# A change to a kernel

A Trainium2 kernel in raw Bass. Each change is traced through the code before it is run; then its result is given, and at the end why.

## The inputs

From the reference program:

~~~python
D_MODEL = 1024
BATCH = 1
SEQ = 512
DEPTH = 1
MIX_DIM = D_MODEL
RWKV_HEADS = 8
RWKV_HEAD_DIM = 64
RWKV_DIM = RWKV_HEADS * RWKV_HEAD_DIM
LORA_W = 64
LORA_A = 64
LORA_G = 128
DIFF_HEADS = 4
DIFF_HEAD_DIM = 64
DIFF_DIM = DIFF_HEADS * 2 * DIFF_HEAD_DIM
RWKV_COLS = 3 * RWKV_DIM + LORA_W + LORA_A + LORA_G
DIFF_COLS = 3 * DIFF_DIM
IN_COLS = RWKV_COLS + DIFF_COLS
Q_BLOCK = 128
D_FF = 2816
CONV_WIDTH = 3
DECAY_SCALE = math.exp(-0.5)
RWKV_LN_EPS = 64e-5
NORM_EPS = 1e-6
SUBLN_EPS = 1e-5
NEG_INF = -1e30
D_CONV = D_MODEL // 2
D_POOL = D_MODEL // 2
D_SC = D_MODEL // 2
CONV_A_K = 31
SC_K = 3
POOL_WINDOWS = (2, 4, 8, 16)
N_POOL_GROUPS = len(POOL_WINDOWS)
POOL_GROUP_DIM = D_POOL // N_POOL_GROUPS
POOL_OUT_DIM = D_MODEL // N_POOL_GROUPS
MAX_WINDOW = max(POOL_WINDOWS)
N_BRANCH = 3
PROJ_SPLITS = (D_CONV, 2 * D_CONV, 2 * D_CONV + D_POOL, 2 * D_CONV + D_POOL + D_SC,
               2 * D_CONV + D_POOL + 2 * D_SC, 2 * D_CONV + D_POOL + 3 * D_SC)
def setup_inputs(seed=0):
    out = dict(first_inputs(seed))
    for name, value in second_inputs(seed + 1).items():
        if name != "x":
            out[name + "_2"] = value
    return out
def setup_inputs(seed=0):
    import zlib
    import numpy as np
    out = dict(_drawn_inputs(seed))
    spreads = {}
    factors = {'k_k': 6.963,
     'ln_x_b': 4.177,
     'lambda_q1': 5.401,
     'conv_b': 2.723,
     'norm_mix_g_2': 3.634,
     'conv_a_b_2': 21.926,
     'ln_a_g_2': 34.076,
     'ln_a_b_2': 30.727,
     'pool_scale_2': 7.391,
     'norm_x_g_2': 8.0,
     'norm_mem_g_2': 8.0,
     'norm_ffn_g_2': 4.288,
     'b_rg_2': 29.867,
     'b_re_2': 49.485,
     'norm_f_g_2': 7.901}
    for name, (base, spread) in spreads.items():
        noise = np.random.default_rng([zlib.crc32(name.encode()), seed]).standard_normal(out[name].shape)
        drawn = base * np.exp(spread * noise) if base else spread * noise
        out[name] = __import__('jax').numpy.asarray(drawn.astype(out[name].dtype))
    for name, factor in factors.items():
        out[name] = (out[name] * factor).astype(out[name].dtype)
    return out
~~~

## The kernel

This version passes the check below. Parts that the changes do not touch are left out, as marked.

~~~python
import math
from contextlib import ExitStack
import concourse.bass as bass
from concourse import mybir
F32 = mybir.dt.float32
F32R = mybir.dt.float32r
ALU = mybir.AluOpType
ACT = mybir.ActivationFunctionType
AX = mybir.AxisListType
P = 128
D = 1024
S = 512
KT = D // P
TT = S // P
# ... lines 15 to 19 left out
DECAY_SCALE = math.exp(-0.5)
LAM_INIT = 0.8 - 0.6 * math.exp(-0.3 * 0)
# ... lines 22 to 24 left out
RING = 4
# ... lines 26 to 38 left out
NBLK, NTILE = _b, _t
# ... lines 40 to 49 left out
PCOLS = [("ln_attn_pre", 8), ("mu", 14), ("w_decay0", 4), ("w_iclr0", 4), ("k_k", 4), ("k_a", 4), ("r_k", 4),
# ... lines 51 to 53 left out
         ("w_router", KT * 20), ("b_router", 20), ("lam", 4 * HD)]
CCOLS = [("ident", P), ("ones", P), ("blk", P), ("eps", 8), ("alibi", S), ("mask_nr", 2 * HD), ("mask_lv", LEVELS * HD),
         ("reset", S), ("spare", S), ("id64", HD), ("invcnt", 4 * POOL_PAD), ("rank", 4),
         ("upto", P), ("count", P), ("token", 2 * TT), ("base", 16)]
# ... lines 58 to 66 stand in the diff
        out[name] = (at, w)
        at += w
    return out, at
PO, NPAR = offsets(PCOLS)
CO, NCST = offsets(CCOLS)
def build(nc, xT, memT, wstream, params, consts, lora, poolw, normf, out):
    with ExitStack() as ctx:
# ... lines 74 to 76 left out
        KB = 1024
        def at(name, shape, offset, dt=F32):
            assert offset + 4 * math.prod(shape) <= nc.sbuf_usable_end, name
            return nc.alloc_sbuf_tensor_at(name, [P, *shape], dt, offset=offset)
        top_of = {}
        def sb(name, shape, dt=F32):
            top_of[name] = top[0]
# ... lines 84 to 88 left out
        wl = at("wl", [RING, KT, 2, P], top_of["raw"], F32R)
        cst = sb("cst", [NCST])
# ... lines 91 to 96 left out
        sml = sb("sml", [64])
        rs, sd = sml[:, 0:4], sml[:, 4:8]
        lam_d, lam_e, lam_n, g08 = sml[:, 8:10], sml[:, 10:12], sml[:, 12:13], sml[:, 13:14]
        kn = sml[:, 32:40].rearrange("p (t h) -> p t h", h=2)
        vn = sml[:, 40:48].rearrange("p (t h) -> p t h", h=2)
        hn = sml[:, 48:52]
        mx = sml[:, 16:20]
        nmx = sml[:, 20:24]
        den = sml[:, 24:28]
        rden = sml[:, 28:32]
# ... lines 107 to 111 left out
        ar = top[0]
# ... lines 113 to 119 left out
        QT = at("QT", [4, S], ar + 40 * KB)
        KD = at("KD", [4, S], xt_off)
        DV = at("DV", [TT, S], xt_off + 8 * KB)
        SC = at("SC", [2, 2, S], ar + 48 * KB)
        SQO = sq
        ring = top_of["raw"] + 16 * KB
        AT = at("AT", [TT, S], ring + 40 * KB)
        Wt = [at("Wr", [8, S], top_of["raw"]), at("Wx", [8, S], x_off)]
# ... lines 128 to 142 left out
        wo = [top_of["raw"], x_off]
        GTt = [at(f"GT{i}", [NCH, HD], wo[i] + 10 * KB) for i in range(2)]
# ... lines 145 to 150 stand in the diff
        yv = at("yv", [2, S], ar + 52 * KB)
        cpar = at("cpar", [64], ar + 56 * KB)
# ... lines 153 to 158 left out
        wrh = at("wrh", [KT, P], top_of["cst"] + 4 * CO["alibi"][0], F32R)
        wrl = at("wrl", [KT, P], top_of["cst"] + 4 * CO["alibi"][0] + 4 * KB, F32R)
# ... lines 161 to 173 left out
        NF = at("NF", [D], top_of["pw"])
# ... lines 175 to 177 left out
        G1 = at("G1", [TT, 4, P], top_of["cst"] + 4 * CO["alibi"][0], F32R)
# ... lines 179 to 200 left out
        MGa = at("MGa", [4, S], top_of["cst"] + 4 * CO["alibi"][0])
# ... lines 202 to 214 left out
        mb = ctx.enter_context(nc.psum_tensor("mb", [P, 4, S], F32))
        def cs(name, a=0, b=None):
            o, w = CO[name]
            return cst[:, o + a:o + (w if b is None else b)]
# ... lines 219 to 221 left out
        ident, ones, blk = cs("ident"), cs("ones"), cs("blk")
# ... lines 223 to 231 left out
        dchain, achain = sem("dchain"), sem("achain")
        names = ("lam_dot lora_act at_sc at_mx at_e at_p at_t at_te at_o at_sq at_ss at_sd at_done rk_up rk_upg "
# ... lines 234 to 242 left out
        def in_beats(main, side, pairs=4):
            for ct in range(pairs):
                for beat in BEATS:
                    if beat in main:
                        main[beat](ct)
                    for name in SIDE.get(beat, ()):
                        if name in side:
                            side[name](ct + 1)
                        elif name[:-1] in side and name[-1].isdigit():
                            side[name[:-1]](TT * ct + int(name[-1]))
                        elif "head_" + name in side:
                            side["head_" + name](ct)
# ... lines 255 to 274 left out
        def score_of(u, c):
            i = u % TT
            w = (i + 1) * P
            return mb[:, 2 + c, P * (i == 1):P * (i == 1) + w]
        def turned_of(u):
            i = u % TT
            return mb[:, 2, P * (i == 1):P * (i == 1) + (i + 1) * P]
        block = ctx.enter_context(nc.Block())
        @block.sync
        def _(sp):
            first = CO["alibi"][0]
            sp.dma_start(par[:, :], params).then_inc(in_par, 16)
            sp.dma_start(cst[:, 0:first], consts[:, 0:first]).then_inc(in_par, 16)
# ... lines 288 to 292 left out
            sp.dma_start(cst[:, first:], consts[:, first:]).then_inc(in_rest, 16)
# ... lines 294 to 367 left out
        def _(pe):
            mm = nc.tensor.matmul
            def mm3(out_, a, b, start, stop):
                mm(out_, a[0], b[0], start=start, stop=False)
                mm(out_, a[0], b[1], start=False, stop=False)
                return mm(out_, a[1], b[0], start=False, stop=stop)
# ... lines 374 to 402 left out
            def norm_sums(r, nt=TT):
                pe.wait_ge(sq_used, KT * (r + 1))
                for t in range(nt):
                    last = mm(mb[:, 0, t:t + 1], sqa[:, t * P:(t + 1) * P], ones[:, 0:1], start=True, stop=True)
                last.then_inc(st_sum, 1)
            def norm_spread(r, nt=TT):
                pe.wait_ge(rs_ready, NARROW[r])
                for t in range(nt):
                    last = mm(mb[:, 1, t * P:(t + 1) * P], rs[:, t:t + 1].to_broadcast([P, P]), ident,
# ... lines 412 to 416 left out
            def raw_blocks(name, r):
                for b in range(2):
                    n, t = B0[name] + b, T0[name] + 2 * b
                    begin_block(n, t)
                    for k in range(KT):
# ... lines 422 to 428 left out
                        if b == 0 and r in SUMMED:
                            pe.wait_ge(sq_ready, KT * r + k + 1)
                            mm(mb[:, 0, :], ones, sq[:, k % 2, :], start=(k == 0),
                               stop=(k == KT - 1)).then_inc(sq_used, 1)
                        elif b == 0 and k == KT - 1:
                            pe.wait_ge(sq_used, KT * (r + 1))
                            mm(mb[:, 0, :], ones, sqa[:, :], start=True, stop=True).then_inc(st_sum, 1)
            def pair_sums(dst, src):
                for t in range(TT):
                    last = mm(dst[:, 2 * t:2 * t + 2], src[:, t * P:(t + 1) * P],
                              blk.rearrange("p (h c) -> p h c", h=2)[:, :, 0], start=True, stop=True)
                return last
            def pair_spread(dst, src):
                for t in range(TT):
                    for hh in range(2):
                        last = mm(dst[HD * hh:HD * hh + HD, t * P:(t + 1) * P],
                                  src[:, t, hh:hh + 1].to_broadcast([P, HD]), ident, start=True, stop=True)
# ... lines 446 to 462 left out
            def scores(u):
                h, i = divmod(u, TT)
                if u == 0:
                    pe.wait_ge(evac, 26)
                else:
                    pe.wait_ge(s["at_te"], u - (i == 1))
                    if i == 0:
# ... lines 470 to 489 stand in the diff
                    last = mm(mb[:, 2, t:t + 1], SQO[:, 0, t * P:(t + 1) * P], ones[:, 0:1], start=True, stop=True)
                last.then_inc(s["at_ss"], 1)
            def head_spread(h):
                pe.wait_ge(s["at_rr"], h + 1)
                for t in range(TT):
                    last = mm(mb[:, 2, t * P:(t + 1) * P], hn[:, t:t + 1].to_broadcast([P, P]), ident,
                              start=True, stop=True)
                last.then_inc(s["at_sp"], 1)
            def up(ct):
# ... lines 499 to 508 left out
                mm(bank(0, 1), lor[0:64, 0, c], LO[0:64, :], start=True, stop=True)
                mm(bank(1, 1), lor[64:128, 0, c], LO[64:128, :], start=True, stop=True).then_inc(s["rk_up"], 1)
            def up_gate(ct):
                if ct < 4:
                    pe.wait_ge(s["rk_sig"], ct + 1)
                    mm(bank(0, 1), lor[:, 1, ct * P:(ct + 1) * P], GLO[:, :], start=True,
# ... lines 515 to 518 left out
            def turned_in(ct, i, a):
                if i:
                    pe.wait_ge(s["rk_toke"], 4 * ct + i)
                for t in range(TT):
                    last = nc.tensor.transpose(acc[:, 3, t * P:(t + 1) * P], a(t), ident)
                last.then_inc(s["rk_tok"], 1)
            def bonus(ct):
                pe.wait_ge(s["rk_toke"], 4 * ct + 4)
                mm(acc[:, 3, :], blk, Wt[ct % 2][:, 3, :], start=True, stop=True).then_inc(s["rk_bsum"], 1)
            def products(hh, x, left):
                ps = hp(hh)
                for t in range(TT):
                    for c in range(2):
                        o = t * P + HD * c
                        last = mm(bank(hh, x)[hp(c), t * P:(t + 1) * P].rearrange("p (a j) -> p a j", a=2),
                                  left[ps, o:o + HD], AR[ps, t, :, hp(c)], start=True, stop=True)
                return last
            def nr(ct):
# ... lines 537 to 539 left out
                for hh in range(2):
                    ps = hp(hh)
                    for t in range(TT):
                        for c in range(2):
                            o = t * P + HD * c
                            last = mm(turn_bank(hh)[hp(c), t * HD:(t + 1) * HD], AR[ps, t, 0, hp(c)],
# ... lines 546 to 555 stand in the diff
                for hh in range(2):
# ... lines 557 to 562 stand in the diff
                        last = mm(out_[hp(c), t * HD:(t + 1) * HD], left(hp(c), t), right(hp(c), t),
                                  start=True, stop=True)
                return last
            def turn_t(hh):
                by_halves(turn_bank(hh), lambda p, t: Tm[p, hh, t, :],
                          lambda p, t: ident[p, p]).then_inc(s["rk_tt"], 1)
            def level(l):
                def run(ct):
# ... lines 571 to 575 left out
                    if l == 4:
                        turn(TT * ct)
                        turn(TT * ct + 1)
# ... lines 579 to 612 left out
            def wu(ct):
                for hh in range(2):
                    pe.wait_ge(s["rk_tte"], 12 * ct + 10 + hh + 1)
                    pe.wait_ge(s["rk_xe"], 2 * ct + hh + 1)
                    for t in range(TT):
                        for c in range(2):
                            last = mm(bank(hh, 0)[hp(c), t * P:(t + 1) * P], TTm[hp(c), hh, t, :],
                                      AXb[hp(c), t, hh].rearrange("p a b -> p (a b)"), start=True, stop=True)
                    last.then_inc(s["rk_wu"], 1)
            def gh(ct):
                for hh in range(2):
                    ps = hp(hh)
                    pe.wait_ge(s["rk_wue"], 2 * ct + hh + 1)
                    for c in range(NCH):
                        t, cp = c // 2, hp(c % 2)
                        g, h = slice(t * HD, (t + 1) * HD), slice(256 + t * HD, 256 + (t + 1) * HD)
                        mm(acc[ps, c % 2, g], WU[cp, hh, t, 0:HD], Btok[cp, t, ps], start=True, stop=True)
# ... lines 630 to 635 stand in the diff
                    for t in range(TT):
                        for hh in range(2):
                            last = mm(bank(c, 1)[hp(hh), t * HD:(t + 1) * HD], WU[hp(c), hh, t, 0:HD],
                                      NR[hp(c), hh, t, 1, :], start=True, stop=True)
                    last.then_inc(s["rk_z"], 1)
            def y1(ct):
                for t in range(TT):
                    for c in range(2):
                        for hh in range(2):
                            o = acc[hp(hh), c, t * HD:(t + 1) * HD]
                            mm(o, WU[hp(c), hh, t, HD:P], NR[hp(c), hh, t, 1, :], start=True, stop=False)
                            last = mm(o, Vtok[hp(c), t, hp(hh)], AKRK[hp(c), hh, t, 1, :], start=False,
                                      stop=True)
                last.then_inc(s["rk_y1"], 1)
            def enter(c):
                def run(ct):
# ... lines 652 to 654 left out
                    for hh in range(2):
                        ps = slice(HD * hh, HD * hh + HD)
                        last = mm(mb[ps, 0, 0:HD], GTt[ct % 2][ps, c - 1, :], STt[ct % 2][ps, c - 1, :],
# ... lines 658 to 668 left out
            def y(ct):
# ... lines 670 to 673 left out
                for c in range(1, NCH):
                    for hh in range(2):
                        last = mm(acc[hp(hh), y_bank(ct), c * HD:(c + 1) * HD], STt[ct % 2][hp(hh), c, :],
# ... lines 677 to 681 left out
            def mu(ct):
                pe.wait_ge(s["rk_ys"], ct + 1)
                mm(mean_bank(ct), blk, Wt[ct % 2][:, 0, :], start=True, stop=True).then_inc(s["rk_mu"], 1)
# ... lines 685 to 691 left out
            up(0)
            up_gate(0)
            def last_mu(ct):
                if ct == 3:
                    mu(ct)
                    head_spread(ct)
            def last_var(ct):
                if ct == 3:
# ... lines 700 to 706 stand in the diff
            for b in range(1, 4):
                n, t = B0["out"] + b, T0["out"] + 2 * b
# ... lines 709 to 716 left out
            def group(name, i, hidden, need=None, spread=None, first=0):
# ... lines 718 to 722 left out
                for b in range(first, hidden):
                    if spread is not None and b % 2 == 0:
                        spread(i, b // 2)
                    block_tiles(n_of(b), t0 + 2 * b, (B0[name] + b) % RING, (T0[name] + 2 * b) % 4,
                                need=need if b == first else None)
# ... lines 728 to 732 left out
            group("ffn", 0, 8, need=(xn_ready, 9), first=2)
# ... lines 734 to 738 left out
            def pooled(m):
# ... lines 740 to 743 left out
                mm(mb[:, 2 + m % 2, :], pw[:, m // 2, (m % 2) * P:(m % 2 + 1) * P], PL[:, m // 2, :],
# ... lines 745 to 761 left out
            for b in range(4):
                n, t = B0["gate"] + 10 + b, T0["gate"] + 24 + 2 * b
                block_tiles(n, t, n % RING, t % 4)
                if b == 0:
                    pe.wait_ge(s["la_in"], 1)
                    mm(mb[:, 0, :], ones, sqa[:, :], start=True, stop=True).then_inc(s["la_mu"], 1)
                elif b == 1:
                    pe.wait_ge(s["la_sum"], 4)
                    for x in range(TT):
                        last = mm(mb[:, 1, x:x + 1], sqa[:, x * P:(x + 1) * P], ones[:, 0:1], start=True,
                                  stop=True)
                    last.then_inc(s["la_var"], 1)
                elif b == 2:
                    pe.wait_ge(s["la_rr"], 1)
                    for y in range(TT):
                        last = mm(mb[:, 1, y * P:(y + 1) * P], hn[:, y:y + 1].to_broadcast([P, P]), ident,
# ... lines 778 to 794 left out
            def x_scores(u):
                h, i = divmod(u, TT)
# ... lines 797 to 799 left out
                for k in range(2):
                    last = mm(x_bank(u), QX[:, 2 * h + k, i * P:(i + 1) * P], KX[:, 2 * h + k, :],
                              start=(k == 0), stop=(k == 1))
                last.then_inc(s["xs_sc"], 1)
            def x_turn(u):
# ... lines 805 to 807 left out
                for j in range(2):
                    last = nc.tensor.transpose(mb[:, 2 + u % 2, j * P:(j + 1) * P], PX[:, u % 2, j * P:(j + 1) * P],
                                               ident)
                last.then_inc(s["xs_t"], 1)
            def x_out(h):
# ... lines 813 to 815 left out
                for v in range(2):
                    for j in range(2):
                        last = mm(acc[:, v, :], VX[:, j, h * 256 + v * P:h * 256 + (v + 1) * P], PTx[:, j, :],
# ... lines 819 to 841 left out
            for t in range(TT):
                last = nc.tensor.transpose(acc[:, t, 0:P], LGT[:, t * P:(t + 1) * P], ident)
            last.then_inc(s["rt_lg"], 1)
            def spread_gate(i, e):
# ... lines 846 to 849 left out
                for t in range(TT):
                    last = mm(mb[:, 2 + e % 2, t * P:(t + 1) * P], gcur[:, t, e:e + 1].to_broadcast([P, P]), ident,
# ... lines 852 to 881 left out
            def gathered(i, first=False, last_group=False):
# ... lines 883 to 885 left out
                def turn_hidden(b):
# ... lines 887 to 891 left out
                    nc.tensor.transpose(mb[:, 2 + b % 2, 0:P], tmp[:, b % 2, P:2 * P], ident).then_inc(s["f_ht"], 1)
# ... lines 893 to 938 left out
            for q in range(8):
# ... lines 940 to 943 left out
                for k in range(4):
                    last = nc.tensor.transpose(mb[:, 2 + q % 2, k * P:(k + 1) * P],
                                               XTG[:, 4 * half + k, t * P:(t + 1) * P], ident)
                last.then_inc(s["f_tok"], 1)
            pe.wait_ge(s["f_mask"], 1)
            for t in range(TT + 1):
                for j in range(min(t + 1, TT)):
                    last = mm(mb[:, 0, t * 16:(t + 1) * 16], (uptor if j == t else onesr)[:, :],
# ... lines 952 to 970 left out
            with pe.Else():
                gathered(0, first=True)
# ... lines 973 to 976 left out
        def _(act):
            actv = nc.scalar.activation
            chain_n = [0]
            def link(ins):
                chain_n[0] += 1
                ins.then_inc(achain, 1)
                act.wait_ge(achain, chain_n[0])
# ... lines 984 to 1022 left out
            def square(q, src):
# ... lines 1024 to 1026 left out
            def norm_root(r, nt=TT, preload=True):
                if preload:
                    actv(sml[:, 60:61], cs("eps", 0, 1), ACT.Sqrt)
                if r in WIDE:
# ... lines 1031 to 1034 left out
                    actv(sqa[:, :], mb[:, 0, :], ACT.Sqrt, bias=cs("eps", 0, 1), scale=1.0 / D).then_inc(sd_ready, 1)
                    return
                else:
                    act.wait_ge(st_sum, OTHERS[r])
                    sums = mb[:, 0, 0:nt]
                actv(sd[:, 0:nt], sums, ACT.Sqrt, bias=cs("eps", 0, 1), scale=1.0 / D).then_inc(sd_ready, 1)
# ... lines 1041 to 1047 left out
            for k in range(KT):
# ... lines 1049 to 1051 left out
                square(k, XT[:, k, :])
# ... lines 1053 to 1060 left out
            for b in range(13):
                if 0 < b < 10:
                    ahead(B0["in"] + b)
                if b == 10:
# ... lines 1065 to 1068 left out
                    actv(lam_e, lam_d, ACT.Exp).then_inc(s["lora_act"], 1)
                    act.wait_ge(s["rk_kk"], 1)
                    actv(Wt[0][:, 5, :], Wt[0][:, 4, :], ACT.Square).then_inc(s["rk_ksq"], 1)
                elif b == 11:
                    act.wait_ge(s["rk_kss"], 1)
                    actv(kn, mb[:, 1, 8:16].rearrange("p (t h) -> p t h", h=2), ACT.Sqrt).then_inc(s["rk_ksd"], 1)
                    actv(sml[:, 60:61], cs("eps", 0, 1), ACT.Exp)
                for t in (2 * b, 2 * b + 1):
# ... lines 1077 to 1079 left out
                    elif t < 18:
                        direct(t, QT[:, t - 14, :], acc[:, t % 4, :], 0.125)
                    elif t < 22:
                        direct(t, KD[:, t - 18, :], acc[:, t % 4, :])
                    else:
                        c, j = divmod(t - 22, 2)
                        direct(t, DV[:, 2 * j:2 * j + 2, c * 256:(c + 1) * 256],
                               acc[:, t % 4, :].rearrange("p (a b) -> p a b", a=2))
# ... lines 1088 to 1096 stand in the diff
                h, i = divmod(u, TT)
                act.wait_ge(s["at_t"], u + 1 + (i == 0))
                if i == 0 and h:
                    act.wait_ge(s["at_o"], h)
                actv(AT[:, 0:i + 1, i * P:(i + 1) * P], turned_of(u).rearrange("p (a b) -> p a b", b=P),
                     ACT.Copy).then_inc(s["at_te"], 1)
            def head_square(h):
                act.wait_ge(s["at_o"], h + 1)
                actv(SQO[:, 0, :], mb[:, 3, :], ACT.Square).then_inc(s["at_sq"], 1)
            def head_root(h):
                act.wait_ge(s["at_ss"], h + 1)
                actv(hn, mb[:, 2, 0:TT], ACT.Sqrt, bias=cs("eps", 1, 2), scale=1.0 / P).then_inc(s["at_sd"], 1)
            def gbuf(ct):
                return ev[:, ct % 2, 2:S + 2]
            def up(ct):
                if ct < 4:
                    W = Wt[ct % 2]
                    act.wait_ge(s["rk_up"], ct + 1)
                    actv(W[:, 0, :], bank(0, 1), ACT.Tanh, bias=pr("w_decay0", ct), scale=0.5)
                    actv(W[:, 1, :], bank(1, 1), ACT.Tanh, bias=pr("w_iclr0", ct), scale=0.5).then_inc(s["rk_sig"], 1)
            def up_gate(ct):
# ... lines 1118 to 1126 left out
            def exps(ct):
                if ct < 4:
                    W = Wt[ct % 2]
                    act.wait_ge(s["rk_cum"], 2 * ct + 1)
                    actv(W[:, 6, :], W[:, 2, :], ACT.Exp).then_inc(s["rk_exp"], 1)
# ... lines 1132 to 1138 stand in the diff
                if ct < 4:
                    act.wait_ge(s["rk_kss"], ct + 1)
                    actv(kn, mb[:, 1, 8:16].rearrange("p (t h) -> p t h", h=2), ACT.Sqrt).then_inc(s["rk_ksd"], 1)
# ... lines 1142 to 1151 left out
            def turned_t(l):
                def run(ct):
# ... lines 1154 to 1165 left out
                    elif l < LEVELS - 1:
                        if l == 2:
                            actv(sml[:, 60:61], cs("eps", 0, 1), ACT.Exp)
                        if l < 4:
                            exp(TT * ct + l - 2)
                        else:
                            turned(TT * ct)
                            turned(TT * ct + 1)
# ... lines 1174 to 1176 left out
                    elif l == LEVELS - 1:
                        ax(ct)
                        turned_t(LEVELS)(ct)
                        exp(TT * ct + 2)
                return run
            def wu(ct):
# ... lines 1183 to 1189 left out
            def mu(ct):
# ... lines 1191 to 1193 left out
            def var(ct):
                act.wait_ge(s["rk_var"], ct + 1)
                actv(vn, var_bank(ct)[:, 0:2 * TT].rearrange("p (t h) -> p t h", h=2), ACT.Sqrt, bias=cs("eps", 2, 3),
                     scale=1.0 / HD).then_inc(s["rk_sd"], 1)
            def affine(ct):
                W = Wt[ct % 2]
# ... lines 1200 to 1209 stand in the diff
            def last_var(ct):
                if ct == 3:
                    var(ct)
# ... lines 1213 to 1222 stand in the diff
                    act.wait_ge(sq_used, q - 1)
                actv(sq[:, q % 2, :], acc[:, t % 4, :], ACT.Square).then_inc(sq_ready, 1)
# ... lines 1225 to 1233 left out
            for m in range(KT):
                act.wait_ge(x_ready, m + 1)
                raw_upper(2, m, "ln_ffn_pre")
                square(16 + m, XT[:, m, :])
# ... lines 1238 to 1243 left out
            def group(name, i, hidden):
# ... lines 1245 to 1248 left out
                for b in range(hidden + 4):
# ... lines 1250 to 1261 left out
                    if b >= hidden and k == 2 and name == "ffn":
                        for m in (2 * (b - hidden), 2 * (b - hidden) + 1):
                            act.wait_ge(s["acc_added"], m + 1)
                            square(24 + m, Fo[:, m, :])
# ... lines 1266 to 1269 left out
            for m in range(KT):
                act.wait_ge(x_ready, 8 + m + 1)
                raw_upper(4, m, "norm_mix")
                square(32 + m, XT[:, m, :])
# ... lines 1274 to 1300 left out
            for b in range(4):
# ... lines 1302 to 1312 left out
                elif b == 1:
                    actv(sml[:, 60:61], cs("eps", 0, 1), ACT.Sqrt)
                    act.wait_ge(s["la_var"], 1)
                    actv(hn, mb[:, 1, 0:TT], ACT.Sqrt, bias=cs("eps", 0, 1),
                         scale=2.0 / D).then_inc(s["la_sd"], 1)
                elif b == 2:
                    for c in range(4):
                        act.wait_ge(s["la_y"], c + 1)
                        actv(CA[:, c, :], CA[:, c, :], ACT.Silu, bias=pr("ln_a_b", c),
# ... lines 1322 to 1328 left out
            for k in range(KT):
                square(40 + k, MT[:, k, :])
# ... lines 1331 to 1336 left out
            for m in range(KT):
                act.wait_ge(x_ready, 16 + m + 1)
                square(48 + m, XT[:, m, :])
# ... lines 1340 to 1357 left out
            def x_exp(u):
                act.wait_ge(s["xs_mx"], u + 1)
                actv(EXx[:, u % 2, :], x_bank(u), ACT.Exp, bias=nmx[:, u % 4:u % 4 + 1],
                     accum_out=den[:, u % 4:u % 4 + 1]).then_inc(s["xs_e"], 1)
            def x_parts(b):
                for m in (2 * b, 2 * b + 1):
                    act.wait_ge(x_ready, 24 + m + 1)
                    actv(XRH[:, m, :], XT[:, m, :], ACT.Copy).then_inc(s["rx_hi"], 1)
                    square(56 + m, XT[:, m, :])
# ... lines 1367 to 1369 left out
            def x_turned(u):
                h, i = divmod(u, TT)
# ... lines 1372 to 1453 left out
            for x in range(2):
                a, e = ((1, 2), (11, 12))[x]
                act.wait_ge(s["rt_sub"], 1 + x)
                actv(rt[:, e, :], rt[:, a, :], ACT.Exp).then_inc(s["rt_exp"], 1)
# ... lines 1458 to 1468 left out
            def row_sums(first, per):
                for t in range(TT):
                    act.wait_ge(s["xf_ready"], first + per * (t + 1))
                    link(actv(sq[:, :, :].rearrange("p a b -> p (a b)"), XTK[:, t, :], ACT.Square,
                              accum_out=fss[:, t:t + 1]))
                    link(actv(fsd[:, t:t + 1], fss[:, t:t + 1], ACT.Sqrt, bias=cs("eps", 0, 1), scale=1.0 / D))
                    act.nop().then_inc(s["fs_ready"], 1)
            chained = chain_n[0]
            with act.If(crowded > 0):
# ... lines 1478 to 1482 left out
                actv(sml[:, 63:64], cs("eps", 0, 1), ACT.Sqrt)
# ... lines 1484 to 1490 left out
            with act.Else():
                act.nop().then_inc(s["f_ye"], 1)
                actv(sml[:, 62:63], cs("eps", 0, 1), ACT.Silu)
                gathered(0, first=True)
# ... lines 1495 to 1499 left out
        def _(dve):
            v = nc.vector
            state = {"sem": dchain, "base": 0, "n": 0}
            def link(ins):
                state["n"] += 1
                ins.then_inc(state["sem"], 1)
                dve.wait_ge(state["sem"], state["base"] + state["n"])
# ... lines 1507 to 1604 left out
            for t, dst in enumerate(dsts):
# ... lines 1606 to 1610 left out
                v.scalar_tensor_tensor(out=dst, in0=tmp[:, t % 2, :], scalar=pr("mu", t), in1=e[:, 2:S + 2],
# ... lines 1612 to 1619 left out
            v.tensor_reduce(lam_d, tmp[:, 0, 0:128].rearrange("p (a b) -> p a b", a=2), AX.X,
# ... lines 1621 to 1624 left out
            link(v.tensor_scalar(lam_n, lam_n, -LAM_INIT, None, ALU.add))
            link(v.tensor_scalar(g08, pr("subln", 0), 1.0 - LAM_INIT, None, ALU.mult))
            link(v.tensor_scalar(pr("k_a", 0, 4), pr("k_a", 0, 4), 0.5, None, ALU.mult))
# ... lines 1628 to 1662 stand in the diff
                dve.wait_ge(s["at_sd"], h + 1)
                v.reciprocal(hn, hn).then_inc(s["at_rr"], 1)
            def decay(ct):
                if ct < 4:
# ... lines 1667 to 1669 left out
                    v.tensor_tensor_scan(W[:, 2, :], cs("reset"), W[:, 0, :], 0.0, ALU.mult, ALU.add).then_inc(s["rk_cum"], 1)
# ... lines 1671 to 1687 left out
            def scaled(ct):
# ... lines 1689 to 1702 left out
            def hats(ct):
# ... lines 1704 to 1710 left out
            def hat_r(ct):
# ... lines 1712 to 1717 left out
            def hat(ct):
                if ct == 4:
                    dve.wait_ge(s["at_t"], 16)
# ... lines 1721 to 1728 left out
            def more_in(ct):
# ... lines 1730 to 1733 left out
            def last_in(ct):
# ... lines 1735 to 1737 left out
            def ends(ct):
# ... lines 1739 to 1744 left out
            def bonus(ct):
                dve.wait_ge(s["rk_bsum"], ct + 1)
                v.tensor_tensor(BON[:, :], acc[:, 3, :], V[:, ct, :], ALU.mult).then_inc(s["rk_bonus"], 1)
                link(v.tensor_tensor(GTt[ct % 2][:, :, :], cs("id64").unsqueeze(1).to_broadcast([P, NCH, HD]), pc_of(ct),
                                     ALU.mult))
            def masked(dst, hh, x):
                mask = cs("mask_nr").unsqueeze(1).to_broadcast([P, TT, P])
# ... lines 1752 to 1755 left out
            def lv(l):
                return cs("mask_lv", l * HD, (l + 1) * HD).unsqueeze(1).to_broadcast([P, TT, HD])
            def nr(ct):
                key_hat(ct)
                keys(ct + 1)
                for hh in range(2):
# ... lines 1762 to 1765 left out
                    v.tensor_tensor(Tm[:, hh], Qm[:, hh], cs("id64").unsqueeze(1).to_broadcast([P, TT, HD]),
                                    ALU.add).then_inc(s["rk_tm"], 1)
            def ak(ct):
                if ct:
                    mu(ct - 1)
# ... lines 1771 to 1776 stand in the diff
                        dve.wait_ge(s["rk_q"], 12 * ct + 2 * l + hh + 1)
                        v.tensor_tensor(Qm[:, hh], by_tok(bank(hh, 0)[:, 0:TT * HD]), lv(l),
                                        ALU.mult).then_inc(s["rk_qm"], 1)
                    if ct and l == 2:
                        var(ct - 1)
# ... lines 1782 to 1789 stand in the diff
                        att_weights(TT * ct)
                    if l == 4:
# ... lines 1792 to 1798 left out
                    if l == 1:
                        if ct:
# ... lines 1801 to 1807 stand in the diff
                dve.wait_ge(s["rk_hs"], ct + 1)
                g2 = GT[:, :, :].rearrange("p (t a) j -> p a t j", a=2)
# ... lines 1810 to 1832 left out
            def mu(ct):
# ... lines 1834 to 1840 left out
            def normed(ct, step):
                W = Wt[ct % 2]
                if step == 0:
                    dve.wait_ge(s["rk_vs"], 2 * ct + 1)
                    v.tensor_tensor(W[:, 1, :], W[:, 1, :], mb[:, 1, :], ALU.mult).then_inc(s["rk_vs"], 1)
# ... lines 1846 to 1851 stand in the diff
                    head_norm(ct)
# ... lines 1853 to 1858 stand in the diff
            keys_by_norm(0)
            decay(0)
            scaled(0)
            hats(0)
            hat_r(0)
# ... lines 1864 to 1871 stand in the diff
            v.tensor_tensor(R[:, 3, :], Wt[1][:, 1, :], ev[:, 1, 2:S + 2], ALU.mult).then_inc(s["rk_done"], 1)
            dve.wait_ge(s["rk_done"], 4)
# ... lines 1874 to 2291 left out
            def weighted(h, t):
                weights = 12 if h else -(-(NBLK - t) // RING)
                dve.wait_ge((loaded_2nd if h else loaded)[t], 16 * weights + 16)
# ... lines 2295 to 2361 left out
def pack(inputs):
# ... lines 2363 to 2410 left out
    mu = cols(g["mu_shift"][0])
# ... lines 2412 to 2442 left out
def constants():
# ... lines 2444 to 2450 left out
    eps = np.broadcast_to(np.array([[1e-6, 1e-5, 64e-5] + [0.0] * 5]), (P, 8))
# ... lines 2452 to 2473 left out
~~~

## The check

Each version is built for the chip and then run in the instruction-level simulator with its race detector on. The run must end, and the outputs must be finite and agree with the reference within bounds. A version can fail by a data race, a semaphore race, a deadlock, NaN or inf, wrong values, a read of memory that it has not written, or a refusal by the build. The simulator fills memory that was never written with NaN and refuses most reads of bytes that still belong to an earlier tile.

## Change 1, to the kernel above

~~~diff
--- before.py
+++ after.py
@@ -58,9 +58,9 @@
 BEATS = ["nr", "ak", "l1", "l2", "l3", "l4", "l5", "x", "wu", "gh", "s2", "s3", "y1", "s4", "s5", "s6", "s7",
          "y", "mu", "var"]
 SIDE = {"l1": ["scores0", "scores1"], "l2": ["max1"], "l3": ["weights1"], "l4": ["scores2"], "x": ["weights2"],
-        "wu": ["turn2", "turned2"], "s2": ["up", "max3"], "s3": ["decay", "up_gate", "exp3", "exps"],
-        "s4": ["weights3", "scaled"], "s5": ["turn3", "turned3", "hats", "hat_r"], "s6": ["out", "square", "hat"],
-        "s7": ["sums", "more"], "y": ["root"], "mu": ["ends"]}
+        "wu": ["turned2"], "s2": ["up", "max3"], "s3": ["decay", "up_gate", "exps", "exp3", "root_table"],
+        "s4": ["scaled", "hats"], "s5": ["hat_r", "weights3", "turn3", "turned3"], "s6": ["out", "square", "hat"],
+        "s7": ["out_2nd", "sums", "more"], "y": ["root"], "mu": ["ends"]}
 def offsets(cols):
     at, out = 0, {}
     for name, w in cols:
@@ -145,6 +145,9 @@
         STt = [at(f"ST{i}", [NCH, HD], wo[i] + 8 * KB) for i in range(2)]
         HSt = [at(f"HS{i}", [NCH, HD], wo[i] + 14 * KB) for i in range(2)]
         Fo = at("Fo", [KT, S], ar + 32 * KB)
+        far = at("far", [S], top_of["cst"] + 4 * CO["alibi"][0], F32R)
+        slopes = at("slopes", [P], ar + 56 * KB, F32R)
+        inv = at("inv", [2, 2, P], ar + 56 * KB + 512)
         HH = at("HH", [KT, S], ar, F32R)
         HL = at("HL", [KT, S], ar + 16 * KB, F32R)
         gl = at("gl", [2, S], ar + 48 * KB)
@@ -470,20 +473,32 @@
                         pe.wait_ge(s["at_done"], h)
                 w = (i + 1) * P
                 for c in range(2):
-                    last = mm(score_of(u, c), QT[64 * c:64 * c + 64, h, i * P:(i + 1) * P],
-                              KD[64 * c:64 * c + 64, h, 0:w], start=True, stop=True)
+                    mm(score_of(u, c), QT[64 * c:64 * c + 64, h, i * P:(i + 1) * P],
+                       KD[64 * c:64 * c + 64, h, 0:w], start=True, stop=False)
+                    last = mm(score_of(u, c), slopes[:, :], far[:, S - w:S], start=False, stop=True)
                 last.then_inc(s["at_sc"], 1)
             def turn(u):
                 pe.wait_ge(s["at_p"], u + 1 + (u % TT == 0))
                 for j in range(u % TT + 1):
-                    last = nc.tensor.transpose(turned_of(u)[:, j * P:(j + 1) * P], SC[:, u % 2, 0, j * P:(j + 1) * P], ident)
+                    for c in range(2):
+                        last = mm(turned_of(u)[:, j * P:(j + 1) * P], SC[:, u % 2, c, j * P:(j + 1) * P],
+                                  inv[:, u % 2, c, :], start=(c == 0), stop=(c == 1))
                 last.then_inc(s["at_t"], 1)
-            def head_out(h):
+            def out_part(h, js):
                 pe.wait_ge(s["at_te"], TT * (h + 1))
-                for j in range(TT):
+                for j in js:
                     last = mm(mb[:, 3, j * P:S], DV[:, j, h * P:(h + 1) * P], AT[:, j, j * P:S],
                               start=(j == 0), stop=(j == TT - 1))
-                last.then_inc(s["at_o"], 1)
+                    if j == TT - 1:
+                        last.then_inc(s["at_o"], 1)
+            def head_out(h):
+                out_part(h, (0,) if h < 3 else range(TT))
+            def head_out_2nd(h):
+                if h < 3:
+                    out_part(h, (1,))
+            def last_sums(h):
+                if h == 3:
+                    head_sums(h)
             def head_sums(h):
                 pe.wait_ge(s["at_sq"], h + 1)
                 for t in range(TT):
@@ -546,10 +561,11 @@
                                       BT[ps, o:o + HD], start=True, stop=True)
                     last.then_inc(s["rk_q"], 1)
                 if ct:
-                    head_spread(ct - 1)
+                    out_part(ct - 1, (2, 3))
             def ak(ct):
                 if ct:
                     mu(ct - 1)
+                    head_sums(ct - 1)
                 else:
                     pe.wait_ge(s["rk_g"], 1)
                 pe.wait_ge(s["rk_hat"], 3 * ct + 2)
@@ -557,6 +573,8 @@
                     if hh and ct:
                         pe.wait_ge(s["rk_d"], ct)
                     products(hh, 1, KH).then_inc(s["rk_ak"], 1)
+                if ct:
+                    head_spread(ct - 1)
             def by_halves(out_, left, right):
                 for t in range(TT):
                     for c in range(2):
@@ -630,6 +648,8 @@
                         mm(acc[ps, c % 2, h], Btok[cp, t, ps], WU[cp, hh, t, HD:P], start=True, stop=False)
                         last = mm(acc[ps, c % 2, h], Ktok[cp, t, ps], Vtok[cp, t, ps], start=False, stop=True)
                     last.then_inc(s["rk_gh"], 1)
+                    if hh == 0:
+                        turn(TT * ct + 2)
                 scores(TT * ct + 3)
                 pe.wait_ge(s["rk_bonus"], ct + 1)
                 for c in range(2):
@@ -700,7 +720,7 @@
                     var(ct)
             main = {"nr": nr, "ak": ak, "wu": wu, "gh": gh, "y1": y1, "y": y, "mu": last_mu, "var": last_var}
             main |= {f"l{l}": level(l) for l in range(1, LEVELS)} | {f"s{c}": enter(c) for c in range(2, NCH)}
-            in_beats(main, {"scores": scores, "turn": turn, "head_out": head_out, "head_sums": head_sums,
+            in_beats(main, {"scores": scores, "turn": turn, "head_out": head_out, "head_out_2nd": head_out_2nd, "head_sums": last_sums,
                             "up": up, "up_gate": up_gate})
             var_spread(3)
             out_first(MIXED[3:])
@@ -1088,9 +1108,11 @@
             def exp(u):
                 w = (u % TT + 1) * P
                 act.wait_ge(s["at_mx"], u + 1)
+                if u >= 2:
+                    act.wait_ge(s["at_t"], u - 1)
                 for c in range(2):
                     x = 2 * (u % 2) + c
-                    last = actv(SC[:, u % 2, c, 0:w], SC[:, u % 2, c, 0:w], ACT.Exp, bias=nmx[:, x:x + 1],
+                    last = actv(SC[:, u % 2, c, 0:w], score_of(u, c), ACT.Exp, bias=nmx[:, x:x + 1],
                                 accum_out=den[:, x:x + 1])
                 last.then_inc(s["at_e"], 1)
             def turned(u):
@@ -1132,7 +1154,6 @@
                     actv(W[:, 7, :], W[:, 2, :], ACT.Exp, scale=-1.0)
                     act.wait_ge(s["rk_cum"], 2 * ct + 2)
                     actv(W[:, 3, :], W[:, 3, :], ACT.Exp).then_inc(s["rk_exp"], 1)
-                    actv(sml[:, 60:61], cs("eps", 0, 1), ACT.Sqrt)
                 else:
                     split_hi(13, 16 * (13 // RING + 1), TILES_TO[13 - RING])
             def roots(ct):
@@ -1200,10 +1221,20 @@
                 act.wait_ge(s["rk_vs"], 2 * ct + 2)
                 actv(W[:, 1, :], W[:, 1, :], ACT.Identity, bias=pr("ln_x_b", ct),
                      scale=pr("ln_x_w", ct)).then_inc(s["rk_sd"], 1)
+            def root_table(ct):
+                actv(sml[:, 60:61], cs("eps", 0, 1), ACT.Sqrt)
+            def last_square(h):
+                if h == 3:
+                    head_square(h)
+            def last_root(h):
+                if h == 3:
+                    head_root(h)
             def before_mu(ct):
                 key_square(ct + 1)
                 if ct:
+                    head_square(ct - 1)
                     mu(ct - 1)
+                    head_root(ct - 1)
             def last_mu(ct):
                 if ct == 3:
                     mu(ct)
@@ -1213,10 +1244,11 @@
             up(0)
             up_gate(0)
             exps(0)
+            root_table(0)
             main = {"ak": before_mu, "wu": wu, "gh": gh, "mu": last_mu, "var": last_var}
             main |= {f"l{l}": turned_t(l) for l in range(1, LEVELS)}
-            in_beats(main, {"exp": exp, "turned": turned, "head_square": head_square, "head_root": head_root,
-                            "up": up, "up_gate": up_gate, "exps": exps})
+            in_beats(main, {"exp": exp, "turned": turned, "head_square": last_square, "head_root": last_root, "up": up,
+                            "up_gate": up_gate, "exps": exps, "root_table": root_table})
             def taken_out(t, dst, q):
                 act.wait_ge(acc_ready, t + 1)
                 if q >= 2:
@@ -1628,35 +1660,29 @@
             v.tensor_scalar(pr("w_decay0", 0, 8), pr("w_decay0", 0, 8), 0.5, None, ALU.mult).then_inc(s["lora_act"], 1)
             v.tensor_scalar(GLO[:, :], GLO[:, :], 0.5, 0.5, ALU.mult, ALU.add).then_inc(s["lora_act"], 1)
             lowered[0] = B0["out"] + 3
-            def att_scaled(u):
-                h, i = divmod(u, TT)
-                w = (i + 1) * P
-                slope = 2.0 ** (-8.0 * (h + 1) / 4)
+            def att_max(u):
+                i = u % TT
+                w, first = (i + 1) * P, P * (i == 1)
                 dve.wait_ge(s["at_sc"], u + 1 + (i == 0))
                 if u >= 2:
-                    dve.wait_ge(s["at_t"], u - 1)
-                for c in range(2):
-                    link(v.scalar_tensor_tensor(out=SC[:, u % 2, c, 0:w], in0=cs("alibi", S - w, S), scalar=slope,
-                                                in1=score_of(u, c), op0=ALU.mult, op1=ALU.add))
-            def att_top(u):
-                w = (u % TT + 1) * P
+                    dve.wait_ge(s["at_e"], u - 1)
                 x = slice(2 * (u % 2), 2 * (u % 2) + 2)
-                link(v.tensor_reduce(mx[:, x], SC[:, u % 2, :, 0:w], AX.X, ALU.max))
+                link(v.tensor_reduce(mx[:, x], mb[:, 2:4, first:first + w], AX.X, ALU.max))
                 v.tensor_scalar(nmx[:, x], mx[:, x], -1.0, None, ALU.mult).then_inc(s["at_mx"], 1)
-            def att_max(u):
-                att_scaled(u)
-                att_top(u)
+            def slopes_of(h):
+                return v.tensor_scalar(slopes[:, :], ident, 2.0 ** (-8.0 * (h + 1) / 4), None, ALU.mult)
             def att_weights(u):
-                w, x = (u % TT + 1) * P, 2 * (u % 2)
-                a, b = SC[:, u % 2, 0, 0:w], SC[:, u % 2, 1, 0:w]
+                x = 2 * (u % 2)
                 dve.wait_ge(s["at_e"], u + 1)
                 link(v.reciprocal(rden[:, x:x + 2], den[:, x:x + 2]))
                 link(v.tensor_scalar(rden[:, x + 1:x + 2], rden[:, x + 1:x + 2], lam_n, None, ALU.mult))
-                link(v.tensor_scalar(a, a, rden[:, x:x + 1], None, ALU.mult))
-                v.scalar_tensor_tensor(out=a, in0=b, scalar=rden[:, x + 1:x + 2], in1=a, op0=ALU.mult,
-                                       op1=ALU.add).then_inc(s["at_p"], 1)
+                for c in range(2):
+                    last = v.tensor_scalar(inv[:, u % 2, c, :], ident, rden[:, x + c:x + c + 1], None, ALU.mult)
+                last.then_inc(s["at_p"], 1)
             def head_norm(h):
                 dve.wait_ge(s["at_sp"], h + 1)
+                if h < 3:
+                    slopes_of(h + 1)
                 link(v.tensor_scalar(tmp[:, 0, :], mb[:, 2, :], g08, None, ALU.mult))
                 v.tensor_tensor(OO[:, h, :], mb[:, 3, :], tmp[:, 0, :], ALU.mult).then_inc(s["at_done"], 1)
             def head_root(h):
@@ -1771,6 +1797,8 @@
                 for hh in range(2):
                     dve.wait_ge(s["rk_ak"], 2 * ct + hh + 1)
                     masked(AKRK, hh, 1)
+                if ct:
+                    head_root(ct - 1)
             def level(l):
                 def run(ct):
                     for hh in range(2):
@@ -1782,8 +1810,6 @@
                     if l == 2:
                         key_root(ct + 1)
                         att_max(TT * ct)
-                    if l == 5:
-                        att_scaled(TT * ct + 2)
                     if l == 3:
                         if ct:
                             normed(ct - 1, 0)
@@ -1801,7 +1827,7 @@
                             head_norm(ct - 1)
                         ends(ct)
                     if l == 5:
-                        att_top(TT * ct + 2)
+                        att_max(TT * ct + 2)
                 return run
             def gh(ct):
                 GT, ST, HS = GTt[ct % 2], STt[ct % 2], HSt[ct % 2]
@@ -1846,6 +1872,9 @@
                 else:
                     dve.wait_ge(s["rk_sd"], 2 * ct + 2)
                     v.tensor_tensor(R[:, ct, :], W[:, 1, :], ev[:, ct % 2, 2:S + 2], ALU.mult).then_inc(s["rk_done"], 1)
+            def last_root(h):
+                if h == 3:
+                    head_root(h)
             def last_mu(ct):
                 if ct == 3:
                     mu(ct)
@@ -1853,6 +1882,8 @@
             def last_var(ct):
                 if ct == 3:
                     var(ct)
+            v.tensor_copy(far[:, :], cs("alibi"))
+            slopes_of(0)
             dve.wait_ge(acc_ready, 20)
             keys(0)
             key_root(0)
@@ -1864,8 +1895,7 @@
             hat(0)
             main = {"nr": nr, "ak": ak, "x": bonus, "gh": gh, "y1": y1, "y": y, "mu": last_mu, "var": last_var}
             main |= {f"l{l}": level(l) for l in range(1, LEVELS)} | {f"s{c}": enter(c) for c in range(2, NCH)}
-            in_beats(main, {"max": att_max, "weights": att_weights, "head_root": head_root,
-                            "decay": decay, "hat_r": hat_r, "scaled": scaled, "hats": hats, "hat": hat, "ends": last_in, "more": more_in})
+            in_beats(main, {"max": att_max, "weights": att_weights, "head_root": last_root, "decay": decay, "hat_r": hat_r, "scaled": scaled, "hats": hats, "hat": hat, "ends": last_in, "more": more_in})
             dve.wait_ge(s["rk_vs"], 7)
             link(v.tensor_tensor(Wt[1][:, 1, :], Wt[1][:, 1, :], mb[:, 1, :], ALU.mult))
             link(v.tensor_scalar(Wt[1][:, 1, :], Wt[1][:, 1, :], pr("ln_x_w", 3), pr("ln_x_b", 3), ALU.mult, ALU.add))
~~~

### Trace

1. Hunks in order.
- `SIDE`: moves `turn2`, `hats`, `weights3`, `exp3`; adds `root_table`, `out_2nd`.
- Buffers: `far` (F32R over the alibi constants), `slopes` at ar+56 KB (512 B), `inv` at ar+56.5 KB (2 KB).
- PE `scores`: adds a `slopes`/`far` matmul in banks 2 and 3. `turn` becomes two accumulating matmuls with `inv`. `head_out` is split by j.
- PE `nr`, `ak`, `gh`: j = 2, 3 in `nr`; sums and spread in `ak`; `turn(4ct+2)` inside `gh`.
- ACT: `exp` reads PSUM and waits on `at_t`; square and root move to `before_mu`; the Sqrt preload becomes `root_table`.
- DVE: `att_max` reads PSUM; `att_weights` writes `inv`; `slopes_of` is added; `head_root` moves to `ak`; `far` is filled before the loop.

2. Space. `SC` is 2·2·512·4 = 8 KB from ar+48 KB, so it ends at ar+56 KB, where `slopes` starts. `slopes` ends at ar+56.5 KB and `inv` at ar+58.5 KB. `cpar` shares this place in a later stage. Other occupants, if any, stand in left-out lines. `far` is 2 KB, exactly the alibi columns.

3. Are the new operands legal and correct? `far` is written by `v.tensor_copy(far[:, :], cs("alibi"))` at identical addresses, element for element, so no element is overwritten before its own read. `slopes` is written by `tensor_scalar` with an F32R output. The matmul gives `slopes.T @ far`, a diagonal times alibi, hence slope·alibi per row. The slopes are 2^-2 to 2^-8, and the slice `far[:, S - w:S]` matches the old alibi slice. The pair is start=True, stop=False and then start=False on the same region, so it adds. Values close.

4. Does DVE have the alibi before copying it? It arrives under `in_rest`. A DVE wait on `in_rest` can only stand in left-out lines. The printed lines do not settle it.

5. Who orders `far` and `slopes` before `scores(0)`? PE reaches l1 after `pe.wait_ge(s["rk_hat"], 3 * ct + 2)`, and `rk_hat` comes from the hat work that follows the copy in the DVE queue, which the Trainium skill calls strict FIFO. For head h+1, `slopes_of(h + 1)` precedes the `at_done` increment of `head_norm(h)`, and `scores(4h+4)` waits for `at_done` >= h+1. The overwrite follows `at_sp` >= h+1, and PE issues `head_spread(h)` after `scores(4h+3)`, with matmuls completing in program order. Both directions close.

6. Reuse of `SC`, `inv`, `den`, `nmx`. Take u = 2. `exp(2)` waits for `at_t` >= 1, so `turn(0)` has read SC slot 0 and inv slot 0. `turn(0)` itself waited for `at_p` >= 2, so `den` slots 0 and 1 are consumed. `att_weights(2)` waits for `at_e` >= 3 and inherits this. `att_max(2)` waits for `at_e` >= 1, so `nmx[:, 0:2]` is free. At u = 15 the waits are `at_t` >= 14 and `at_e` >= 14, the same distance. `rden` is linked before `inv` reads it. Closed.

7. Scores now stay in PSUM until `exp`. Can PE overwrite them? `turn(0)` writes bank 2 after `at_p` >= 2, so exps 0 and 1 have finished. `scores(2)` waits for `at_te` >= 2, and `scores(3)` for `at_te` >= 3. `out_part(0, (0,))` writes bank 3 after `at_te` >= 4. Each implies the matching exp. Closed for writes against reads.

8. Can ACT and DVE read one bank together? `att_max(4ct+1)` waits for `at_e` >= 4ct, which does not cover `exp(4ct)`. At l2 DVE runs `att_max(4ct)` and then `max1`, while ACT may run `exp(4ct)` from columns 0:128 of banks 2 and 3. DVE reads columns 128:384 of the same banks. The Trainium skill's PSUM page says that ScalarE and VectorE reads in one bank and quadrant collide on silicon. Nothing printed orders the pair. No byte is written by either side in PSUM, so as a memory race in the simulator it is two reads of disjoint columns. Whether the check counts read against read is not shown. This stays the main risk.

9. The new transpose. `turn` computes `SC.T @ diag(inv)`, giving SC[q,k]·inv[q] at [k,q]. c = 0 starts and c = 1 adds, with `-lam` inside `rden[:, x+1]`. For each j the pair is adjacent, so the next start=True in bank 2 clears bits only after a finished group. The result equals the old weighted sum.

10. The split output. For h = 0, j = 0 runs at s6, j = 1 at s7, and j = 2, 3 in `nr(1)`, where the last increments `at_o` to 1. Does something use bank 3 between them? The old code held the finished output there from s6 to `head_norm` at the next l1, so the y, mu and var work at those beats could not write it. `AT` is kept, since `turned(4)` waits for `at_o` >= 1. For h = 3, `range(TT)` runs whole at s6, and `last_sums(3)`, `last_square`, `last_root` follow their beats. Names resolve: "out_2nd" reaches `head_out_2nd` by the "head_" rule.

11. Deadlock in `ak(1)`? PE: `mu(0)`, then `head_sums(0)` waits for `at_sq` >= 1. ACT: `head_square(0)` needs `at_o` = 1, given in `nr(1)`; then `mu(0)` needs `rk_d`, which DVE's `mu(0)` gives after `rk_mu`, issued before `head_sums`; then `head_root(0)` needs `at_ss`. DVE: masked products need `rk_ak`, which PE gives before `head_spread`; then `head_root(0)` needs `at_sd`. PE `head_spread(0)` then gets `at_rr`, and DVE l1 gets `at_sp`. No cycle. Bank 2 was idle for turned data by then, since `at_te` >= 4.

12. Deadlock in `gh`? PE hh = 0 needs `rk_wue` from ACT `wu`, which precedes `turned2`. `turn(4ct+2)` waits for `at_p` >= 4ct+3, given by `weights2` at beat x. ACT `turned2` then gets `at_t` = 4ct+3, and `scores(4ct+3)` gets `at_te`. `max3` at s2, `exp3` at s3, `weights3` and `turn3` at s5 run in dependency order; `exps` before `exp3` needs, for ct < 4, only `decay`, which DVE issues at s3 after `max3`. No cycle.

13. Do the moved `hats` touch something PE still reads? They go from s5 to s4, both after `y1` and before `y`. Their bodies are left out, but their waits travel with them.

14. Weighing. Values, byte hazards and waits close. Two matters remain: the unordered ACT/DVE reads of step 8, and the unseen `in_rest` wait. The riskiest new access is the PSUM read in `exp`; its overwrite is closed by `pe.wait_ge(s["at_p"], u + 1 + (u % TT == 0))`. The forecast is a pass, with a bank conflict as the main alternative.

Verdict before the run: it passes the check (chance of passing: 64 in 100).

### Result

The version failed with a data race.

~~~text
PsumBankConflict: PSUM bank conflict (core 0): DVE READ(mb) and the earlier Activation READ(mb) both use PSUM bank 6, partitions 0-31, and nothing orders them: the earlier instruction is Activation instruction #87 and engine DVE is only synchronized with Activation instructions through #85.
Prior Instruction I-11864 : ACT Activation wait:S[at_mx]>=1 out=[dt.float32@SC_73_set:[[2048, 128], [1, 128]], dt.float32@sml_59_set+24:[[64, 128], [1, 1]]] in=[dt.float32@mb_set+1024:[[2048, 128], [1, 128]], dt.float32@sml_59_set+20:[[64, 128], [1, 1]], 1, 0] func=ActivationFunctionType.Exp 
Current Instruction I-14667 : DVE TensorReduce wait:S[at_sc]>=2 out=[dt.float32@sml_59_set+18:[[64, 128], [1, 2]]] in=[dt.float32@mb_set+1152:[[2048, 128], [512, 2], [1, 256]]] op=AluOpType.max axis=AxisListType.X  update:S[dchain]++1
~~~

## Trying a fix

Step 8 found this. DVE's `mb_set+1152`, 256 wide, is `att_max(1)`; Activation #87 at `mb_set+1024` is the first half of `exp(0)`, both in bank 6. DVE is synchronized only through #85. `att_max(u)` must wait for `exp(u - 1)`, for every u above 0.

~~~diff
--- before.py
+++ after.py
@@ -1665,6 +1665,6 @@
                 w, first = (i + 1) * P, P * (i == 1)
                 dve.wait_ge(s["at_sc"], u + 1 + (i == 0))
-                if u >= 2:
-                    dve.wait_ge(s["at_e"], u - 1)
+                if u:
+                    dve.wait_ge(s["at_e"], u)
                 x = slice(2 * (u % 2), 2 * (u % 2) + 2)
                 link(v.tensor_reduce(mx[:, x], mb[:, 2:4, first:first + w], AX.X, ALU.max))
~~~

`at_e` >= u covers both halves of `exp(u - 1)`, and `exp(u)` waits for `at_mx` from `att_max(u)`, so reads of banks 2 and 3 alternate and the next increment follows the wait. Only i = 1 gains a real wait. It could deadlock if ACT's l2 work needed DVE's l3 work; that is unlikely, though left-out lines bear on it. A later fault that this one hid, in `inv` space or the moved `hats`, is the larger risk. Chance of passing: 75 in 100.

The patched version passed the check.

The pass confirms the missing order as the fault; nothing was run on a chip. The patch cures it: `att_max(4ct+1)` now follows `exp(4ct)`, and the scores still stay in PSUM. Of the changed waits, only those of `att_max(4ct+1)` order anything new, since for other u the wait adds nothing that `at_te` had not ordered. The feared deadlock and the feared faults in `inv` and `hats` did not show; those fears rested on left-out lines.

## Why change 1 failed

The rule comes from the message and from the Trainium skill's PSUM page: two engines in one bank and quadrant must be ordered, reads included. In the original kernel only DVE's `att_scaled` read the scores from PSUM; `exp` read `SC` in SBUF. A chip would be harmed if the reads overlapped: that page measured ScalarE-read with VectorE-read collisions giving errors and mostly wrong data.

The trace in hindsight. Step 8 found the exact pair, with "Nothing printed orders the pair". It kept the pair as the main risk, but called it, as a memory race in the simulator, "two reads of disjoint columns" and said that "Whether the check counts read against read is not shown". The list under "The check" names a data race and does not mention bank conflicts, so that remark was true as far as it went. But the PSUM page, which the step itself cites, counts reads against reads, at disjoint columns too. An unordered pair that the chip forbids should have weighed against a pass.

Step 14 named a bank conflict as the main alternative and still forecast a pass. Step 13 closed on "their waits travel with them" for bodies that stand in left-out lines; that is an assumption, not a check. Neither that nor the unseen `in_rest` wait of step 4 showed as a fault in the patched version, which leaves both untouched. The deciding counts of step 7, such as `at_te` >= 2 before `scores(2)`, hold.

To carry over. When a change adds or moves an engine's access to PSUM, list every other engine's access to that bank and quadrant, reads and disjoint columns included, and require an order for each pair, by one wait or by a chain of waits. A pair found unordered in one bank and quadrant is itself the fault.
